# A change to a kernel

A Trainium2 kernel in raw Bass. Each change is traced through the code before it is run; then its result is given, and at the end why.

## The inputs

From the reference program:

~~~python
D_MODEL = 1024
BATCH = 1
SEQ = 512
DEPTH = 1
D_RNN = D_MODEL
RG_HEADS = 4
RG_BLOCK = D_RNN // RG_HEADS
RG_C = 8.0
CONV4_WIDTH = 4
D_CONV = D_MODEL
CONV3_WIDTH = 3
D_FF = ((8 * D_MODEL + 3 * 256 - 1) // (3 * 256)) * 256
PLE_DIM = 256
EPS = 1e-6
IN_SPLITS = (D_RNN, D_RNN, D_CONV, D_CONV, D_CONV, D_MODEL, D_MODEL)
W_IN = sum(IN_SPLITS)
IN_OFFSETS = tuple(int(v) for v in np.cumsum(IN_SPLITS)[:-1])
NEG_INF = -1e30
FORCE_SCORE = 1e9
ROPE_THETA = 500000.0
Q_BLOCK = 128
A_HEADS = 8
A_KV_HEADS = 2
A_HEAD_DIM = 64
A_ROPE_DIM = A_HEAD_DIM // 4
CMP_LEN = 32
CMP_STRIDE = 16
CMP_HIDDEN = 256
SLC_LEN = 64
SLC_TOPK = 16
WINDOW = 512
A_WIDTH = A_HEADS * A_HEAD_DIM
A_KV_WIDTH = A_KV_HEADS * A_HEAD_DIM
B_HEADS = 8
Q_LORA = 256
KV_LORA = 128
B_NOPE = 64
B_ROPE = 32
B_V = 64
B_QK = B_NOPE + B_ROPE
B_WIDTH = B_HEADS * B_V
MIX_WIDTH = A_WIDTH + B_WIDTH
IN_WIDTH = sum(IN_SIZES)
P_HEADS = 8
N_KEYS = 128
N_EXPERTS = N_KEYS * N_KEYS
P_KEY_DIM = 256
P_TOPK = 16
def setup_inputs(seed=0):
    out = dict(first_inputs(seed))
    for name, value in second_inputs(seed + 1).items():
        if name != "x":
            out[name + "_2"] = value
    return out
def setup_inputs(seed=0):
    import zlib
    import numpy as np
    out = dict(_drawn_inputs(seed))
    spreads = {}
    factors = {'b_rg_r': 8.0,
     'b_rg_i': 8.0,
     'g_ple': 6.576,
     'norm1_gain_2': 3.051,
     'nsa_q_gain_2': 8.0,
     'nsa_kc_gain_2': 8.0,
     'nsa_ks_gain_2': 8.0,
     'nsa_kw_gain_2': 8.0,
     'mla_q_lora_gain_2': 5.869,
     'mla_kv_lora_gain_2': 5.195,
     'mla_q_gain_2': 6.182,
     'mla_k_gain_2': 5.782,
     'out_gain_a_2': 5.44,
     'out_gain_b_2': 5.339,
     'norm2_gain_2': 8.0,
     'peer_w_q_2': 5.312,
     'peer_sub_keys_2': 5.328,
     'peer_u_2': 5.869,
     'peer_v_2': 5.294}
    for name, (base, spread) in spreads.items():
        noise = np.random.default_rng([zlib.crc32(name.encode()), seed]).standard_normal(out[name].shape)
        drawn = base * np.exp(spread * noise) if base else spread * noise
        out[name] = __import__('jax').numpy.asarray(drawn.astype(out[name].dtype))
    for name, factor in factors.items():
        out[name] = (out[name] * factor).astype(out[name].dtype)
    return out
~~~

## The kernel

This version passes the check below. Parts that the changes do not touch are left out, as marked.

~~~python
from contextlib import ExitStack
import numpy as np
import concourse.bass as bass
from concourse import mybir
ALU = mybir.AluOpType
# ... lines 6 to 11 stand in the diff
D = 1024
DC = D // P
EPS = 1e-6
HEADS_RG = 4
BLOCK_RG = D // HEADS_RG
# ... lines 17 to 20 left out
A_H, A_G, A_D = 8, 2, 64
A_R = A_H // A_G
A_ROT = 16
CMP_LEN, CMP_STRIDE = 32, 16
N_CMP = (T - CMP_LEN) // CMP_STRIDE + 1
B_H, B_NOPE, B_ROPE, B_V = 8, 64, 32, 64
B_QK = B_NOPE + B_ROPE
Q_LORA = 256
TT = T // P
VW = 2 * A_G * A_D + 3 * A_H
ROPE_THETA = 500000.0
MASKED = -1e30
E_H, E_K, N_KEYS = 8, 16, 128
NEG_HUGE = -3.0e38
# ... lines 35 to 41 stand in the diff
def _columns():
    at = 0
    for name, n in (("g_mix", DC), ("lam", DC), ("conv4_w", 4 * DC), ("conv4_b", DC), ("b_r", DC), ("b_i", DC),
                    ("conv3_w", 3 * DC), ("g_ffn", DC), ("g_ple", DC), ("g_final", DC), ("eps", 1),
# ... lines 46 to 65 left out
U_WQ = U_OUT2 + DC
U_KEYS = U_WQ + 2 * E_H
U_EXP = U_KEYS + 2
N_UNITS = U_EXP
CST = {}
def _cst():
    at = 0
# ... lines 73 to 78 left out
NORMS = [DC, DC, DC, DC, DC, 2, 1, 4, 4, DC]
NB = [sum(NORMS[:n]) for n in range(len(NORMS) + 1)]
# ... lines 81 to 86 left out
class Order:
    def __init__(self, eng, sem):
        self.eng, self.sem, self.base, self.n, self.per = eng, sem, 0, 0, 0
    def __call__(self, ins):
        ins.then_inc(self.sem, 1)
        self.n += 1
        self.eng.wait_ge(self.sem, self.base + self.n)
    def enter(self, i, per):
        self.start, self.per = self.base + self.n, per
        self.base, self.n = i * per + self.start, 0
    def leave(self, passes):
        assert self.n == self.per, self.n
        self.base, self.n = self.start + passes * self.per, 0
def build(nc, xT_in, par_in, pT_in, cst_in, stream, pos_in, u_in, v_in, out):
    with ExitStack() as ctx:
        def sb(name, shape, dt=F32, c=ctx):
            return c.enter_context(nc.sbuf_tensor(name, shape, dt))
        def sem(name):
            return ctx.enter_context(nc.semaphore(name))
        ps = ctx.enter_context(nc.psum_tensor("ps", [P, 8, T], F32))
        ring = sb("ring", [P, RING, UNIT])
        par = sb("par", [P, N_PAR])
# ... lines 109 to 119 stand in the diff
        one = ExitStack()
        merged = sb("merged", [P, DC, T], c=one)
        pw = merged
# ... lines 123 to 162 left out
        v_cur = sb("v_cur", [P, 2, TT, B_V], c=two)
        pr = sb("pr", [P, 3, T], c=two)
        pt = sb("pt", [P, 2, TT, T], c=two)
        st = sb("st", [P, 3, 4], c=two)
# ... lines 167 to 207 stand in the diff
        rsq, rss, rrms, rxn, rrot, rdone = (sem(f"rope_{v}") for v in ("sq", "ss", "rms", "xn", "rot", "done"))
        cur_ready = sem("cur_ready")
        at_s, at_max, at_exp, at_scale, at_t, at_ev, at_pv, at_out = (
            sem(f"at_{v}") for v in ("scores", "max", "exp", "scale", "transposed", "evacuated", "pv", "out"))
        qp_evac, ssq_done, ssq_sqrt, sk_done, sk_evac, rs_ready = (
# ... lines 213 to 222 stand in the diff
        act_order, dve_order = sem("act_order"), sem("dve_order")
        sq_ready, ss_ready, rms_ready, hn_ready = sem("sq_ready"), sem("ss_ready"), sem("rms_ready"), sem("hn_ready")
        z_evac, xc_ready, rg_ready, rg_evac = sem("z_evac"), sem("xc_ready"), sem("rg_ready"), sem("rg_evac")
        th_ready, m2_ready, mlt_ready, a_ready = sem("th_ready"), sem("m2_ready"), sem("mlt_ready"), sem("a_ready")
        chunk_done, sp_exp, sp_ready, sp_abs = sem("chunk_done"), sem("sp_exp"), sem("sp_ready"), sem("sp_abs")
        silu_done, ff_act = sem("silu_done"), sem("ff_act")
        x_add = sem("x_add")
        ple_evac, gate_done = sem("ple_evac"), sem("gate_done")
        out_done = sem("out_done")
        def pc(name, n=1, at=0):
            return par[:, PAR[name] + at:PAR[name] + at + n]
        def cc(name, rows=P):
            a, b = CST[name]
            return cst[0:rows, a:b]
# ... lines 237 to 242 left out
        def _(sp_):
            sp_.dma_start(x[:, :, :], xT_in).then_inc(loaded, 16)
            sp_.dma_start(par[:, :], par_in).then_inc(loaded, 16)
            sp_.dma_start(cst[:, :], cst_in).then_inc(loaded, 16)
            for s in range(RING):
                sp_.dma_start(ring[:, s, :], stream[s, :, :]).then_inc(w_ready[s], 16)
            sp_.dma_start(pT[:, :, :], pT_in).then_inc(loaded, 16)
            sp_.dma_start(posi[:, :], pos_in).then_inc(loaded, 16)
            with sp_.Fori(0, N_UNITS // RING - 1) as i:
                for s in range(RING):
                    sp_.wait_ge(unit_done, i * RING + (s + 1))
                    sp_.dma_start(ring[:, s, :], stream[bass.ds(i * RING + (RING + s), 1), :, :]
                                  .rearrange("a p n -> p (a n)")).then_inc(w_ready[s], 16)
# ... lines 256 to 271 stand in the diff
        def _(pe):
            def need(u, i=None, per=0):
                v = 16 * (u // RING + 1)
                pe.wait_ge(w_ready[u % RING], v if i is None else i * (16 * per // RING) + v)
                return ring[:, u % RING, :]
            def chunk(bank, w, rhs, k0=0, start=True, stop=True, kn=None):
                kn = rhs.shape[1] if kn is None else kn
                for k in range(kn):
                    m = pe.matmul(ps[:, bank, :], w[:, k * P:(k + 1) * P], rhs[:, k0 + k, :],
                                  start=start and k == 0, stop=stop and k == kn - 1)
                return m
            def norm(n):
                for c in range(NORMS[n]):
                    pe.wait_ge(sq_ready, NB[n] + c + 1)
                    m = pe.matmul(ps[:, 7, :], ones, sq[:, c, :], start=c == 0, stop=c == NORMS[n] - 1)
                m.then_inc(ss_ready, 1)
            def residual(u, passes, units):
                rhs = {U_OUT: merged, U_DOWN: act, U_OUT2: oall}[u]
                with pe.Fori(0, passes) as i:
                    for j in range(4 // units):
                        pe.wait_ge(x_add, i * (4 // units) + (X_BASE[u] + j + 1))
                        for h in range(units):
                            w = need(u + j * units + h, i, 4)
                            n = DC if units == 1 else FC // 2
                            chunk(3 + j, w, rhs, k0=h * (FC // 2), kn=n, start=h == 0, stop=h == units - 1)\
                                .then_inc(unit_done, 1)
            pe.wait_ge(loaded, 80)
            norm(0)
            pe.wait_ge(hn_ready, DC)
# ... lines 301 to 422 left out
            def attend(i, units, base):
                per = len(units)
                for s in range(per + 2):
                    if s < per:
# ... lines 427 to 429 left out
                        bank, lo = s % 3, A_D * g
# ... lines 431 to 463 left out
            def output(i, units, u, base):
                per = len(units)
                g, kind, _ = units[u]
                grp = u // TT
                pe.wait_ge(at_ev, i * per + (base + u + 1))
                lo = A_D * g
                first = kind in ("cmp", "mla")
# ... lines 471 to 491 left out
            norm(7)
            norm(8)
            pe.wait_ge(hn_ready, NB[9])
# ... lines 495 to 512 stand in the diff
            for t in range(TT):
                for b in range(4):
                    if n >= 4:
                        pe.wait_ge(sk_evac, 2 * (n - 3))
                    for j in range(4):
                        c = 4 * b + j
                        m = pe.matmul(ps[:, n % 4, j * P:(j + 1) * P], qp[:, c, t * P:(t + 1) * P],
                                      ring[:, (U_KEYS + c // 8) % RING, (c % 8) * P:(c % 8 + 1) * P], start=True, stop=True)
                    m.then_inc(sk_done, 1)
# ... lines 522 to 564 stand in the diff
                for c in range(NORMS[n]):
                    if wait is not None:
                        eng.wait_ge(wait[0], wait[1] + c + 1)
                    if n:
                        eng.wait_ge(ss_ready, n)
                    eng.activation(sq[:, c, :], src[:, at + c, :], ACT.Square).then_inc(sq_ready, 1)
            def rms(n, width=D):
                eng.wait_ge(ss_ready, n + 1)
                if n:
                    eng.wait_ge(hn_ready, NB[n])
                eng.activation(rstd[:, :], ps[:, 7, :], ACT.Sqrt, scale=1.0 / width, bias=pc("eps")).then_inc(rms_ready, 1)
# ... lines 576 to 578 left out
            eng.activation(sp[:, 1, :], sp[:, 0, :], ACT.Exp, scale=-1.0).then_inc(sp_exp, 1)
            rms(0)
            eng.sem_inc(z_evac, Z_BANKS)
            eng.sem_inc(rg_evac, 1)
            eng.wait_ge(sp_ready, 2)
            def z(i, k, func, dst, **kw):
                eng.wait_ge(unit_done, i * 16 + (Z_UNIT[k] + 1))
# ... lines 586 to 688 left out
            def rope_items(i, base, per, rows, src, width, cols=T):
                n = [(i * 2 if i is not None else 0) + (base + j + 1) for j in range(per)]
                for j in range(per):
                    at = bass.ds(i * 2 + j, 1) if i is not None else slice(0, 1)
                    eng.activation(sqt[0:rows, j, 0:cols], src[0:rows, at, 0:cols].rearrange("p a t -> p (a t)"),
                                   ACT.Square).then_inc(rsq, 1)
                for j in range(per):
                    eng.wait_ge(rss, n[j])
                    eng.wait_ge(rdone, n[j])
                    eng.activation(rst[0:rows, j, 0:cols], ps[0:rows, j, 0:cols], ACT.Sqrt, scale=1.0 / width,
                                   bias=par[0:rows, PAR["eps"]:PAR["eps"] + 1]).then_inc(rrms, 1)
# ... lines 700 to 707 left out
            def attend(i, units, base, pvbase):
                per, groups = len(units), len(units) // TT
                for s in range(per + 2):
# ... lines 711 to 718 left out
                    if s >= 2:
# ... lines 720 to 722 left out
                        eng.wait_ge(at_t, i * per + (base + u + 1))
                        if grp >= 2:
                            eng.wait_ge(at_pv, i * groups + (pvbase + grp - 1))
                        if kind == "cmp":
                            eng.activation(pt[0:N_CMP, grp % 2, 0, qt * P:(qt + 1) * P], ps[0:N_CMP, 3 + u % 2, 0:P],
                                           ACT.Copy).then_inc(at_ev, 1)
                        else:
                            eng.activation(pt[:, grp % 2, 0:qt + 1, qt * P:(qt + 1) * P],
                                           ps[:, 3 + u % 2, 0:(qt + 1) * P].rearrange("p (k q) -> p k q", q=P),
                                           ACT.Copy).then_inc(at_ev, 1)
# ... lines 733 to 737 left out
            with eng.Fori(0, B_H // 2) as i:
                attend(i, MLA, S_MLA, A_R * len(NSA) // TT)
                eng.activation(oall[:, bass.ds(i + A_R, 1), :].rearrange("p a t -> p (a t)"), ps[:, 5, :], ACT.Copy)\
                    .then_inc(at_out, 1)
            eng.wait_ge(at_out, 9)
            squares(7, src=oall)
            rms(7, A_H * A_D)
            squares(8, src=oall, at=4)
# ... lines 746 to 757 stand in the diff
            for t in range(TT):
                for b in range(4):
                    eng.wait_ge(sk_done, n + 1)
                    for j in range(2):
# ... lines 762 to 787 stand in the diff
            def scale(n, g, dst, src=x, at=0, g_at=0):
                dve.wait_ge(rms_ready, n + 1)
                step(dve.reciprocal(rstd[:, :], rstd[:, :]))
                for c in range(NORMS[n]):
                    dve.scalar_tensor_tensor(out=dst[:, at + c, :], in0=src[:, at + c, :], scalar=pc(g, at=g_at + c),
                                             in1=rstd[:, :], op0=ALU.mult, op1=ALU.mult).then_inc(hn_ready, 1)
# ... lines 794 to 811 left out
            dve.tensor_scalar(sp[:, 4, :], sp[:, 2, :], RG_C, None, ALU.mult).then_inc(sp_ready, 1)
            dve.tensor_scalar(sp[:, 5, :], sp[:, 2, :], -RG_C, None, ALU.mult).then_inc(sp_ready, 1)
# ... lines 814 to 830 left out
                step(dve.tensor_tensor(prod[:, a, 2:], zb["cc"][:, a, :], zb["cx"][:, a, :], ALU.mult))
                step(dve.tensor_scalar(zb["cc"][:, a, :], prod[:, a, 0:T], pd("conv3_w", c), None, ALU.mult))
# ... lines 833 to 866 left out
            def residual(u, passes, units):
                with dve.Fori(0, passes) as i:
                    for j in range(4 // units):
                        dve.wait_ge(unit_done, i * 4 + (u + (j + 1) * units))
                        xs = x[:, bass.ds(i * (4 // units) + j, 1), :].rearrange("p a t -> p (a t)")
# ... lines 872 to 908 left out
            step(dve.tensor_copy(identb[:, :], cc("ident")))
# ... lines 910 to 924 left out
            def rope_items(i, base, per, rows, src, gain, table, cols=T, sub=None):
                n = [(i * 2 if i is not None else 0) + (base + j + 1) for j in range(per)]
                at = [bass.ds(i * 2 + j, 1) if i is not None else slice(0, 1) for j in range(per)]
# ... lines 928 to 958 left out
            def attend(i, units, base):
                per = len(units)
                for s in range(per + 1):
# ... lines 962 to 967 left out
                    if s >= 1:
# ... lines 969 to 972 left out
                        dve.wait_ge(at_exp, i * per + (base + u + 1))
# ... lines 974 to 978 left out
                        else:
                            col = 2 * P + g * A_R * 3 + ("cmp", "slc", "win").index(kind)
# ... lines 981 to 983 left out
            dve.wait_ge(tok_evac, 2 * TT)
# ... lines 985 to 988 left out
            with dve.Fori(0, B_H // 2) as i:
                step.enter(i, len(MLA))
                attend(i, MLA, S_MLA)
                step.leave(B_H // 2)
            scale(7, "out_gain", oall, src=oall)
            scale(8, "out_gain", oall, src=oall, at=4, g_at=4)
# ... lines 995 to 1002 stand in the diff
                step(dve.match_replace(tmp, vals[:, 0:8], src, NEG_HUGE))
                step(dve.max(vals[:, 8:16], tmp))
                step(dve.max_index(idx[:, 8:16], vals[:, 8:16], tmp))
            bc = [P, E_H, E_K, E_K]
            flat = lambda z: z.rearrange("p a b c -> p (a b c)")
            for i in range(TT):
                dve.wait_ge(sk_evac, i * 8 + 8)
                for h in range(E_H):
                    for k in range(2):
                        src = s_sb[:, slice(i, i + 1), 2 * h + k, :].rearrange("p a n -> p (a n)")
# ... lines 1013 to 1022 left out
                for k in range(2):
# ... lines 1024 to 1027 left out
                    step(dve.tensor_reduce(sel[:, i:i + 1, k, :].rearrange("p a (h k) -> p (a h) k", h=E_H),
                                           oh[:, :, :, :], AX_X, ALU.add))
                dve.wait_ge(tk_exp, i + 1)
                step(dve.tensor_reduce(gs[:, 0, :], ce[:, :, :], AX_X, ALU.add))
                step(dve.reciprocal(gs[:, 1, :], gs[:, 0, :]))
                dve.tensor_tensor(sel[:, i:i + 1, 2, :].rearrange("p a (h k) -> p (a h) k", h=E_H), ce[:, :, :],
# ... lines 1034 to 1052 stand in the diff
                        tok = bass.ds(b * (2 * GB) + j * GB, GB)
                        dve.wait_ge(gx_done, q * (T // GB) + (b * 2 + (j + 1)))
                        dve.tensor_tensor(oh1[:, j, :, :], n1t[:, tok].unsqueeze(1).to_broadcast([P, N_KEYS, GB]),
                                          iota[:, :, :], ALU.is_equal)
                        dve.tensor_tensor(oh2[:, j, 0, :, :], n2q[:, tok].unsqueeze(1).to_broadcast([P, QN, GB]),
                                          iota[:, 0:QN, :], ALU.is_equal).then_inc(oh_eq, 1)
                        dve.wait_ge(oh_eq, q * (T // GB) + (b * 2 + (j + 1)))
                        for k in range(3):
# ... lines 1061 to 1087 stand in the diff
                pool.tensor_copy(q_cur[:, 0, :], qk[:, bass.ds(i, 1), :].rearrange("p a t -> p (a t)")).then_inc(cur_ready, 1)
            pool.wait_ge(rdone, 2 + 7 + 2 * B_H)
            pool.wait_ge(mv_evac, TT)
            with pool.Fori(0, B_H // 2) as i:
                pool.wait_ge(at_out, i + (A_R + 1))
                for h in range(2):
                    for dst, at in ((q_cur, h), (k_cur, B_H + h)):
# ... lines 1095 to 1103 stand in the diff
TWO_PI_PARTS = (6.28125, 0.00193500518798828125, 3.0199159819e-7)
ROUND = 12582912.0
PI_BELOW = 3.1415925
X_BASE = {U_OUT: 0, U_DOWN: 4 + DC, U_GATE: 4 + DC + 2 + DC, U_OUT2: 4 + DC + 2 + DC + DC}
def _feature_major(a):
    return np.ascontiguousarray(a.T.reshape(-1, P, a.shape[0]).transpose(1, 0, 2))
# ... lines 1110 to 1126 left out
def _constants():
# ... lines 1128 to 1143 left out
    for base in (0, A_D):
        a[base:base + A_ROT] = np.tile(inv(A_ROT), 2)
# ... lines 1146 to 1150 left out
def _stream(n):
# ... lines 1152 to 1176 left out
    at = np.cumsum((0, 512, 128, 128, 128, 128, 128, 128, 24, Q_LORA, 128, B_ROPE))
# ... lines 1178 to 1208 left out
def kernel(**inputs):
# ... lines 1210 to 1223 left out
    arrays = {
        "x_in": _feature_major(n["x"][0]), "par_in": np.ascontiguousarray(par),
        "p_in": _feature_major(n["p"][0, 0]), "cst_in": _constants(), "stream_in": _stream(n),
# ... lines 1227 to 1233 stand in the diff
    out = nc.dram_tensor("out", (P, DC, T), F32, kind="ExternalOutput").ap()
    build(nc, *aps, out)
    r = run_bass_kernel_spmd(nc, [arrays], core_ids=[0])
    return np.ascontiguousarray(r.results[0]["out"].transpose(1, 0, 2).reshape(D, T).T)[None]
~~~

## The check

Each version is built for the chip and then run in the instruction-level simulator with its race detector on. The run must end, and the outputs must be finite and agree with the reference within bounds. A version can fail by a data race, a semaphore race, a deadlock, NaN or inf, wrong values, a read of memory that it has not written, or a refusal by the build. The simulator fills memory that was never written with NaN and refuses most reads of bytes that still belong to an earlier tile.

## Change 1, to the kernel above

~~~diff
--- before.py
+++ after.py
@@ -6,6 +6,7 @@
 ACT = mybir.ActivationFunctionType
 F32 = mybir.dt.float32
 BF16 = mybir.dt.bfloat16
+F32R = mybir.dt.float32r
 AX_X = mybir.AxisListType.X
 P = 128
 T = 512
@@ -35,7 +36,12 @@
 assert T // 64 <= 16 and T <= 512
 QN = 32
 GB = 16
-SC = 4
+NQ = N_KEYS // QN
+HB = 4
+E_A = QN
+E_Y = QN // 2
+E_Q = E_A + 2 * E_Y
+EARLY = 24
 RING = 4
 UNIT = FC // 2 * P
 PAR = {}
@@ -109,11 +115,13 @@
         cst = sb("cst", [P, N_CST])
         ones = cst[:, 0:P]
         x = sb("x", [P, DC, T])
-        hn = sb("hn", [P, DC, T])
         rstd = sb("rstd", [P, T])
         identb = sb("identb", [P, P], BF16)
         causalb = sb("causalb", [P, P], BF16)
         cmpb = sb("cmpb", [P, TT, N_CMP], BF16)
+        iota = sb("iota", [P, N_KEYS, GB], BF16)
+        hns = ExitStack()
+        hn = sb("hn", [P, DC, T], c=hns)
         both = ExitStack()
         rope = sb("rope", [P, 4, T], c=both)
         sq = sb("sq", [P, DC, T], c=both)
@@ -167,41 +175,42 @@
         oall = hn
         two.close()
         both.close()
-        three = ExitStack()
-        s_sb = sb("s_sb", [P, TT, 2 * E_H, N_KEYS], c=three)
-        ssq = sb("ssq", [P, TT * E_H], c=three)
-        qs = sb("qs", [P, 2 * E_H, T], c=three)
-        qp = sb("qp", [P, 2 * E_H, T], c=three)
-        three.close()
-        four = ExitStack()
-        s_gone = sb("s_gone", [P, TT, 2 * E_H, N_KEYS], c=four)
-        ssq_gone = sb("ssq_gone", [P, TT * E_H], c=four)
-        tk = sb("tk", [P, 256], c=four)
-        cand = sb("cand", [P, E_K, E_K], c=four)
-        tv = sb("tv", [P, 2, E_H, E_K], c=four)
-        ti = sb("ti", [P, 2, E_H, E_K], mybir.dt.uint32, c=four)
-        tif = sb("tif", [P, 2, E_H, E_K], c=four)
-        cv = sb("cv", [P, E_H, E_K], c=four)
-        ci = sb("ci", [P, E_H, E_K], mybir.dt.uint32, c=four)
-        cm = sb("cm", [P, 2, E_H, E_K], mybir.dt.uint32, c=four)
-        cmf = sb("cmf", [P, 2, E_H, E_K], c=four)
-        ce = sb("ce", [P, E_H, E_K], c=four)
-        oh = sb("oh", [P, E_H, E_K, E_K], c=four)
-        sel = sb("sel", [P, TT, 3, E_H * E_K], c=four)
-        gs = sb("gs", [P, 2, E_H], c=four)
-        four.close()
-        five = ExitStack()
-        gx = sb("gx", [P, QN, T], c=five)
-        vring = sb("vring", [P, 2 * SC, D], c=five)
-        wt = sb("wt", [P, 2 * SC, T], c=five)
-        oh1 = sb("oh1", [P, 2, N_KEYS, GB], BF16, c=five)
-        oh2 = sb("oh2", [P, 2, 4, QN, GB], BF16, c=five)
-        iota = sb("iota", [P, N_KEYS, GB], BF16, c=five)
-        n1t = sb("n1t", [P, T], BF16, c=five)
-        n2q = sb("n2q", [P, T], BF16, c=five)
-        g3 = sb("g3", [P, 3, T], BF16, c=five)
-        gf = sb("gf", [P, 2, T], c=five)
-        five.close()
+        hns.close()
+        ex = ExitStack()
+        spl = sb("spl", [P, 2, 2, D], F32R, c=ex)
+        hh = sb("hh", [P, DC, T], F32R, c=ex)
+        hl = sb("hl", [P, DC, T], F32R, c=ex)
+        ch = ExitStack()
+        qp = sb("qp", [P, 2 * E_H, T], c=ch)
+        fill = sb("fill", [P, EARLY - 16, T], c=ch)
+        s_sb = sb("s_sb", [P, TT, 2 * E_H, N_KEYS], c=ch)
+        ssq = sb("ssq", [P, 2, TT * E_H], c=ch)
+        qs_mem = ExitStack()
+        qs = sb("qs", [P, 4, T], c=qs_mem)
+        qs_mem.close()
+        tk = sb("tk", [P, 256], c=ch)
+        cand = sb("cand", [P, E_K, E_K], c=ch)
+        tv = sb("tv", [P, 2, E_H, E_K], c=ch)
+        ti = sb("ti", [P, 2, E_H, E_K], mybir.dt.uint32, c=ch)
+        tif = sb("tif", [P, 2, E_H, E_K], c=ch)
+        cv = sb("cv", [P, E_H, E_K], c=ch)
+        ci = sb("ci", [P, E_H, E_K], mybir.dt.uint32, c=ch)
+        cm = sb("cm", [P, 2, E_H, E_K], mybir.dt.uint32, c=ch)
+        cmf = sb("cmf", [P, 2, E_H, E_K], c=ch)
+        ce = sb("ce", [P, E_H, E_K], c=ch)
+        oh = sb("oh", [P, E_H, E_K, E_K], c=ch)
+        sel = sb("sel", [P, TT, 3, E_H * E_K], c=ch)
+        gs = sb("gs", [P, 2, E_H], c=ch)
+        ch.close()
+        gb = sb("gb", [P, QN, T], c=ex)
+        wsp = sb("wsp", [P, 2, 2, 2 * T], F32R, c=ex)
+        oh1 = sb("oh1", [P, 2, N_KEYS, GB], BF16, c=ex)
+        oh2 = sb("oh2", [P, 2, 4, QN, GB], BF16, c=ex)
+        n1t = sb("n1t", [P, T], BF16, c=ex)
+        n2q = sb("n2q", [P, T], BF16, c=ex)
+        g3 = sb("g3", [P, 3, T], BF16, c=ex)
+        gf = sb("gf", [P, 2, T], c=ex)
+        ex.close()
         in_evac, tok_evac, blk_ready, hid_ready = sem("in_evac"), sem("tok_evac"), sem("blk_ready"), sem("hid_ready")
         kc_evac, m_done, m_evac, mv_evac = sem("kc_evac"), sem("m_done"), sem("m_evac"), sem("mv_evac")
         rope_ang, rope_ready = sem("rope_ang"), sem("rope_ready")
@@ -213,10 +222,10 @@
             sem(v) for v in ("qp_evac", "ssq_done", "ssq_sqrt", "sk_done", "sk_evac", "rs_ready"))
         tk_sub, tk_exp, sel_ready, selt_done = (sem(v) for v in ("tk_sub", "tk_exp", "sel_ready", "selt_done"))
         oh_eq, n2_next = sem("oh_eq"), sem("n2_next")
-        iota_ready, oh_ready, gx_done, gx_evac, gx_evac2 = (
-            sem(v) for v in ("iota_ready", "oh_ready", "gx_done", "gx_evac", "gx_evac2"))
-        v_ready = [sem(f"v_ready{j}") for j in range(2 * SC)]
-        gelu_done, wt_ready, y_done, y_add = (sem(v) for v in ("gelu_done", "wt_ready", "y_done", "y_add"))
+        iota_ready, oh_ready, gx_done, gx_evac = (sem(v) for v in ("iota_ready", "oh_ready", "gx_done", "gx_evac"))
+        hi_done, lo_done, e_done, hh_ready, hl_ready, hn_used = (sem(v) for v in ("hi_done", "lo_done", "e_done", "hh_ready", "hl_ready", "hn_used"))
+        wh_ready, wl_ready, qs_used, ssq_sum = (sem(v) for v in ("wh_ready", "wl_ready", "qs_used", "ssq_sum"))
+        gelu_done, y_add = sem("gelu_done"), sem("y_add")
         w_ready = [sem(f"w_ready{s}") for s in range(RING)]
         unit_done = sem("unit_done")
         loaded = sem("loaded")
@@ -256,16 +265,19 @@
             for u in range(N_UNITS // RING * RING, N_UNITS):
                 sp_.wait_ge(unit_done, u - RING + 1)
                 sp_.dma_start(ring[:, u % RING, :], stream[u, :, :]).then_inc(w_ready[u % RING], 16)
-            u0 = U_EXP
-            with sp_.Fori(0, N_KEYS // (2 * SC)) as i:
-                for j in range(2 * SC):
-                    sp_.wait_ge(unit_done, i * (2 * SC) + (u0 + j - RING + 1))
-                    sp_.dma_start(ring[:, (u0 + j) % RING, 0:D], u_in[bass.ds(i * (2 * SC) + j, 1), :, :]
-                                  .rearrange("a p n -> p (a n)")).then_inc(w_ready[(u0 + j) % RING], 16)
-                    sp_.wait_ge(y_done, i * (2 * DC) + DC * (j // SC + 1))
-                    sp_.dma_start(vring[:, j, :], v_in[bass.ds(i * (2 * SC) + j, 1), :, :]
-                                  .rearrange("a p n -> p (a n)")).then_inc(v_ready[j], 16)
-            sp_.wait_ge(y_add, 4 + N_KEYS // SC * DC)
+            sp_.wait_ge(unit_done, U_EXP)
+            sp_.sem_inc(lo_done, RING)
+            with sp_.Fori(0, NQ) as q:
+                for first, count, src, half in ((0, E_A, u_in, 0), (E_A, E_Y, v_in, 0), (E_A + E_Y, E_Y, v_in, 1)):
+                    with sp_.Fori(0, count // RING) as i:
+                        for j in range(RING):
+                            sp_.wait_ge(lo_done, q * E_Q + i * RING + (first + j + 1))
+                            if src is u_in:
+                                unit = u_in[bass.ds(q * E_A + i * RING + j, 1), :, :]
+                            else:
+                                unit = v_in[bass.ds(q * (2 * E_Y) + i * RING + (half * E_Y + j), 1), :, :]
+                            sp_.dma_start(ring[:, j, 0:D], unit.rearrange("a p n -> p (a n)")).then_inc(w_ready[j], 16)
+            sp_.wait_ge(y_add, HB + NQ * DC)
             sp_.dma_start(out, x[:, :, :]).then_inc(out_done, 16)
             sp_.wait_ge(out_done, 16)
         @block.tensor
@@ -495,18 +507,19 @@
             residual(U_OUT2, 2, 1)
             norm(9)
             pe.wait_ge(hn_ready, NB[10])
-            for c in range(2 * E_H):
-                w = need(U_WQ + c)
-                if c >= 4:
-                    pe.wait_ge(qp_evac, 2 * (c - 3))
-                chunk(c % 4, w, hn).then_inc(unit_done, 1)
-            pe.wait_ge(qp_evac, 4 * E_H)
-            for t in range(TT):
-                for h in range(E_H):
-                    for k in range(2):
-                        m = pe.matmul(ps[:, 6, t * E_H + h:t * E_H + h + 1], qs[:, 2 * h + k, t * P:(t + 1) * P],
-                                      ones[:, 0:1], start=k == 0, stop=k == 1)
-            m.then_inc(ssq_done, 1)
+            for c in range(2 * E_H + 1):
+                if c < 2 * E_H:
+                    w = need(U_WQ + c)
+                    if c >= 4:
+                        pe.wait_ge(qp_evac, 2 * (c - 3))
+                    chunk(c % 4, w, hn).then_inc(unit_done, 1)
+                if c:
+                    pe.wait_ge(qp_evac, 2 * c)
+                    for t in range(TT):
+                        col = (c - 1) % 2 * TT * E_H + t * E_H + (c - 1) // 2
+                        m = pe.matmul(ps[:, 6, col:col + 1], qs[:, (c - 1) % 4, t * P:(t + 1) * P], ones[:, 0:1],
+                                      start=True, stop=True)
+                    m.then_inc(qs_used, 1)
             need(U_KEYS)
             need(U_KEYS + 1)
             n = 0
@@ -522,43 +535,66 @@
                     n += 1
             pe.wait_ge(sk_evac, 32)
             pe.sem_inc(unit_done, 2)
-            for t in range(TT):
-                pe.wait_ge(sel_ready, t + 1)
-                for k in range(3):
-                    m = pe.transpose(ps[:, k, t * P:(t + 1) * P], sel[:, t, k, :], cc("ident"))
-            m.then_inc(selt_done, 1)
-            pe.wait_ge(selt_done, 1)
-            pe.sem_inc(y_done, 2 * DC)
-            with pe.Fori(0, N_KEYS // QN) as q:
+            pe.sem_inc(hn_used, 1)
+            def split_products(bank, w, k0, kn, n, high, low, first, last):
+                for k in range(kn):
+                    for part, rhs in ((0, high), (0, low), (1, high)):
+                        m = pe.matmul(ps[:, bank, :], w[:, part, k0 + k * n:k0 + k * n + P], rhs(k),
+                                      start=first and k == 0 and part == 0 and rhs is high,
+                                      stop=last and k == kn - 1 and part == 1)
+                return m
+            def experts_in(q):
+                with pe.Fori(0, E_A // 4) as i:
+                    for j in range(4):
+                        pe.wait_ge(lo_done, q * E_Q + i * 4 + (RING + j + 1))
+                        pe.wait_ge(gelu_done, q * E_A + i * 4 + (j + 1))
+                        split_products(j, spl[:, j % 2, :, :], 0, DC, P, lambda k: hh[:, k, :], lambda k: hl[:, k, :],
+                                       True, True).then_inc(e_done, 1)
+            def spread(q):
                 with pe.Fori(0, T // GB // 2) as b:
-                    pe.wait_ge(y_add, q * (QN // SC * DC) + 4)
                     for j in range(2):
-                        blkn = (q * (T // GB) + b * 2) + (j + 1)
-                        pe.wait_ge(oh_ready, blkn)
-                        pe.wait_ge(gx_evac if j == 0 else gx_evac2, (q * (T // GB // 2) + b) + 1)
+                        pe.wait_ge(oh_ready, q * (T // GB) + b * 2 + (j + 1))
+                        pe.wait_ge(gx_evac, q * (T // GB) + b * 2 + (j + 1))
                         for t in range(GB):
                             for k in range(3):
                                 m = pe.matmul(ps[:, 4 + j, t * QN:(t + 1) * QN], oh1[:, j, :, t], oh2[:, j, 1 + k, :, t],
                                               start=k == 0, stop=k == 2)
                         m.then_inc(gx_done, 1)
-                with pe.Fori(0, QN // (2 * SC)) as i:
-                    pe.wait_ge(gx_evac, q * (T // GB // 2) + (T // GB // 2 + 1))
-                    pe.wait_ge(gx_evac2, q * (T // GB // 2) + (T // GB // 2 + 1))
-                    sc = (q * (QN // (2 * SC)) + i)
-                    for j in range(2 * SC):
-                        pe.wait_ge(w_ready[(U_EXP + j) % RING], sc * (2 * SC // RING * 16) + 16 * ((U_EXP + j) // RING + 1))
-                        pe.wait_ge(gelu_done, sc * (2 * SC) + (j + 1))
-                        chunk(j % SC, ring[:, (U_EXP + j) % RING, :], hn).then_inc(unit_done, 1)
-                    for h in range(2):
-                        for j in range(SC):
-                            pe.wait_ge(v_ready[SC * h + j], sc * 16 + 16)
-                        pe.wait_ge(wt_ready, sc * (2 * SC) + (SC * (h + 1) + 1))
-                        for c in range(DC):
-                            pe.wait_ge(y_add, sc * (2 * DC) + (h * DC + c + 1))
-                            for j in range(SC):
-                                m = pe.matmul(ps[:, 4 + c % 4, :], vring[:, SC * h + j, c * P:(c + 1) * P],
-                                              wt[:, SC * h + j, :], start=j == 0, stop=j == SC - 1)
-                            m.then_inc(y_done, 1)
+            def experts_out(q):
+                for half in range(2):
+                    def unit(i, j, first, last):
+                        e = q * E_Q + i * 4 + (E_A + half * E_Y + j)
+                        pe.wait_ge(lo_done, e + (RING + 1))
+                        pe.wait_ge(wl_ready, q * (2 * E_Y) + i * 4 + (half * E_Y + j + 1))
+                        for k in range(2):
+                            for c in range(HB):
+                                m = split_products(4 + c, spl[:, j % 2, :, :], k * HB * P + c * P, 1, P,
+                                                   lambda _: wsp[:, j % 2, 0, k * T:(k + 1) * T],
+                                                   lambda _: wsp[:, j % 2, 1, k * T:(k + 1) * T],
+                                                   first and k == 0, last and k == 1)
+                        m.then_inc(e_done, 1)
+                    pe.wait_ge(gx_evac, q * (T // GB) + (T // GB + 2)) if half == 0 else None
+                    pe.wait_ge(y_add, q * DC + (half * HB + HB))
+                    for j in range(4):
+                        unit(0, j, j == 0, False)
+                    with pe.Fori(1, E_Y // 4 - 1) as i:
+                        for j in range(4):
+                            unit(i, j, False, False)
+                    for j in range(4):
+                        unit(E_Y // 4 - 1, j, False, j == 3)
+            pe.wait_ge(hl_ready, DC)
+            experts_in(0)
+            for t in range(TT):
+                pe.wait_ge(sel_ready, t + 1)
+                for k in range(3):
+                    m = pe.transpose(ps[:, 4 + k, t * P:(t + 1) * P], sel[:, t, k, :], cc("ident"))
+            m.then_inc(selt_done, 1)
+            spread(0)
+            experts_out(0)
+            with pe.Fori(1, NQ) as q:
+                experts_in(q)
+                spread(q)
+                experts_out(q)
         @block.scalar
         def _(eng):
             def squares(n, wait=None, src=x, at=0):
@@ -746,12 +782,17 @@
             rms(8, B_H * B_V)
             squares(9, (x_add, X_BASE[U_OUT2] + 4))
             rms(9)
+            for c in range(DC):
+                eng.wait_ge(hn_ready, NB[9] + c + 1)
+                eng.activation(hh[:, c, :], hn[:, c, :], ACT.Copy).then_inc(hh_ready, 1)
             for c in range(2 * E_H):
                 eng.wait_ge(unit_done, U_WQ + c + 1)
                 eng.activation(qp[:, c, :], ps[:, c % 4, :], ACT.Copy).then_inc(qp_evac, 1)
-                eng.activation(qs[:, c, :], ps[:, c % 4, :], ACT.Square).then_inc(qp_evac, 1)
-            eng.wait_ge(ssq_done, 1)
-            eng.activation(ssq[:, :], ps[:, 6, 0:TT * E_H], ACT.Sqrt, scale=1.0 / (2 * N_KEYS), bias=pc("eps"))\
+                if c >= 4:
+                    eng.wait_ge(qs_used, c - 3)
+                eng.activation(qs[:, c % 4, :], ps[:, c % 4, :], ACT.Square).then_inc(qp_evac, 1)
+            eng.wait_ge(ssq_sum, 1)
+            eng.activation(ssq[:, 0, :], ssq[:, 0, :], ACT.Sqrt, scale=1.0 / (2 * N_KEYS), bias=pc("eps"))\
                 .then_inc(ssq_sqrt, 1)
             eng.wait_ge(rs_ready, 1)
             n = 0
@@ -762,26 +803,66 @@
                         h = 2 * b + j
                         eng.activation(s_sb[:, t, 2 * h:2 * h + 2, :].rearrange("p a n -> p (a n)"),
                                        ps[:, n % 4, j * 256:(j + 1) * 256], ACT.Copy,
-                                       scale=ssq[:, t * E_H + h:t * E_H + h + 1]).then_inc(sk_evac, 1)
+                                       scale=ssq[:, 0, t * E_H + h:t * E_H + h + 1]).then_inc(sk_evac, 1)
                     n += 1
-            for t in range(TT):
+            eng.wait_ge(sk_evac, 2 * 4 * TT)
+            eng.sem_inc(gelu_done, 4)
+            def weights(t):
                 eng.wait_ge(tk_sub, t + 1)
                 eng.activation(ce[:, :, :], ce[:, :, :], ACT.Exp).then_inc(tk_exp, 1)
-            eng.wait_ge(selt_done, 1)
-            eng.sem_inc(gelu_done, SC)
-            eng.sem_inc(gx_evac2, 1)
-            with eng.Fori(0, N_KEYS // QN) as q:
-                eng.wait_ge(wt_ready, q * QN + 1)
-                with eng.Fori(0, T // GB // 2) as b:
-                    eng.wait_ge(gx_done, q * (T // GB) + (b * 2 + 4))
-                    eng.activation(gx[:, :, bass.ds(b * (2 * GB) + GB, GB)],
-                                   ps[:, 5, :].rearrange("p (t n) -> p n t", n=QN), ACT.Copy).then_inc(gx_evac2, 1)
-                with eng.Fori(0, QN // (2 * SC)) as i:
-                    sc = q * (QN // (2 * SC)) + i
-                    for j in range(2 * SC):
-                        eng.wait_ge(unit_done, sc * (2 * SC) + (U_EXP + j + 1))
-                        eng.wait_ge(y_done, sc * (2 * DC) + DC * (j // SC + 1))
-                        eng.activation(wt[:, j, :], ps[:, j % SC, :], ACT.Gelu_apprx_tanh).then_inc(gelu_done, 1)
+            def high(e, j):
+                eng.wait_ge(w_ready[j % RING], e * (16 // RING) + (16 * (U_EXP // RING + 1) - j % RING * (16 // RING)))
+                eng.wait_ge(e_done, e + 1)
+                eng.activation(spl[:, j % 2, 0, :], ring[:, j % RING, 0:D], ACT.Copy).then_inc(hi_done, 1)
+            def gelus(q, i0, i1):
+                with eng.Fori(i0, i1) as i:
+                    for j in range(4):
+                        eng.wait_ge(e_done, q * E_Q + i * 4 + (2 + j + 1))
+                        high(q * E_Q + i * 4 + (j + 2), j + 2)
+                        eng.activation(gb[:, bass.ds(i * 4 + j, 1), :].rearrange("p a t -> p (a t)"), ps[:, j, :],
+                                       ACT.Gelu_apprx_tanh).then_inc(gelu_done, 1)
+            def w_high(at, j):
+                eng.activation(wsp[:, j % 2, 0, :], gb[:, at, :].rearrange("p a t -> p (a t)"), ACT.Copy)\
+                    .then_inc(wh_ready, 1)
+            def outs(q, last):
+                eng.wait_ge(gx_evac, q * (T // GB) + (T // GB + 2))
+                w_high(slice(0, 2), 0)
+                w_high(slice(2, 4), 1)
+                for half in range(2):
+                    e0 = E_A + half * E_Y
+                    with eng.Fori(0, E_Y // 4 - 1) as i:
+                        for j in range(4):
+                            eng.wait_ge(e_done, q * E_Q + i * 4 + (e0 + 2 + j + 1))
+                            high(q * E_Q + i * 4 + (e0 + j + 2), j + 2)
+                            w_high(bass.ds(i * 8 + (2 * (j + 2)), 2), j)
+                    for j in range(4):
+                        e = q * E_Q + (e0 + E_Y - 4 + j)
+                        eng.wait_ge(e_done, e + 3)
+                        if not (last and half == 1 and j >= 2):
+                            high(e + 2, j + 2)
+                        if j < 2:
+                            w_high(slice(QN - 4 + 2 * j, QN - 2 + 2 * j), j)
+                        elif half == 0:
+                            w_high(slice(2 * j - 4, 2 * j - 2), j)
+            eng.wait_ge(hn_used, 1)
+            eng.wait_ge(hl_ready, DC)
+            eng.sem_inc(e_done, 2)
+            for j in range(2):
+                high(j, j)
+            gelus(0, 0, 3)
+            weights(0)
+            gelus(0, 3, EARLY // 4)
+            weights(1)
+            eng.wait_ge(sel_ready, 2)
+            gelus(0, EARLY // 4, E_A // 4)
+            weights(2)
+            weights(3)
+            outs(0, False)
+            with eng.Fori(1, NQ - 1) as q:
+                gelus(q, 0, E_A // 4)
+                outs(q, False)
+            gelus(NQ - 1, 0, E_A // 4)
+            outs(NQ - 1, True)
         @block.vector
         def _(dve):
             step = Order(dve, dve_order)
@@ -995,8 +1076,11 @@
             dve.sem_inc(x_add, 4)
             residual(U_OUT2, 2, 1)
             scale(9, "norm2", hn)
+            dve.wait_ge(qs_used, 2 * E_H)
+            step(dve.tensor_copy(ssq[:, :, :].rearrange("p a n -> p (a n)"), ps[:, 6, 0:2 * TT * E_H]))
+            dve.tensor_tensor(ssq[:, 0, :], ssq[:, 0, :], ssq[:, 1, :], ALU.add).then_inc(ssq_sum, 1)
             dve.wait_ge(ssq_sqrt, 1)
-            dve.reciprocal(ssq[:, :], ssq[:, :]).then_inc(rs_ready, 1)
+            dve.reciprocal(ssq[:, 0, :], ssq[:, 0, :]).then_inc(rs_ready, 1)
             def top16(vals, idx, src, tmp):
                 step(dve.max(vals[:, 0:8], src))
                 step(dve.max_index(idx[:, 0:8], vals[:, 0:8], src))
@@ -1034,19 +1118,17 @@
                                   gs[:, 1, :].unsqueeze(2).to_broadcast([P, E_H, E_K]), ALU.mult).then_inc(sel_ready, 1)
                 dve.wait_ge(sel_ready, i + 1)
             dve.wait_ge(selt_done, 1)
-            step(dve.tensor_copy(n1t[:, :], ps[:, 0, :]))
-            step(dve.tensor_copy(n2q[:, :], ps[:, 1, :]))
-            step(dve.tensor_copy(g3[:, 0, :], ps[:, 2, :]))
-            step(dve.tensor_tensor(gf[:, 0, :], ps[:, 2, :], g3[:, 0, :], ALU.subtract))
+            step(dve.tensor_copy(n1t[:, :], ps[:, 4, :]))
+            step(dve.tensor_copy(n2q[:, :], ps[:, 5, :]))
+            step(dve.tensor_copy(g3[:, 0, :], ps[:, 6, :]))
+            step(dve.tensor_tensor(gf[:, 0, :], ps[:, 6, :], g3[:, 0, :], ALU.subtract))
             step(dve.tensor_copy(g3[:, 1, :], gf[:, 0, :]))
             step(dve.tensor_tensor(gf[:, 1, :], gf[:, 0, :], g3[:, 1, :], ALU.subtract))
             step(dve.tensor_copy(g3[:, 2, :], gf[:, 1, :]))
             dve.sem_inc(gx_done, 2)
-            dve.sem_inc(gx_evac, 1)
-            dve.sem_inc(wt_ready, 1)
-            dve.sem_inc(y_add, 4)
+            dve.sem_inc(gx_evac, 2)
+            dve.sem_inc(y_add, HB)
             dve.wait_ge(iota_ready, 1)
-            NQ = N_KEYS // QN
             with dve.Fori(0, NQ) as q:
                 with dve.Fori(0, T // GB // 2) as b:
                     for j in range(2):
@@ -1061,27 +1143,30 @@
                             o = dve.tensor_tensor(oh2[:, j, 1 + k, :, :], oh2[:, j, 0, :, :],
                                                   g3[:, k, tok].unsqueeze(1).to_broadcast([P, QN, GB]), ALU.mult)
                         o.then_inc(oh_ready, 1)
-                    dve.wait_ge(gx_done, q * (T // GB) + (b * 2 + 3))
-                    dve.tensor_copy(gx[:, :, bass.ds(b * (2 * GB), GB)], ps[:, 4, :].rearrange("p (t n) -> p n t", n=QN))\
-                        .then_inc(gx_evac, 1)
+                    for j in range(2):
+                        g = gb[:, :, bass.ds(b * (2 * GB) + j * GB, GB)]
+                        dve.wait_ge(gelu_done, q * E_A + (4 + E_A))
+                        dve.wait_ge(gx_done, q * (T // GB) + (b * 2 + (2 + j + 1)))
+                        dve.tensor_tensor(g, g, ps[:, 4 + j, :].rearrange("p (t n) -> p n t", n=QN), ALU.mult)\
+                            .then_inc(gx_evac, 1)
                 dve.wait_ge(oh_ready, q * (T // GB) + T // GB)
                 dve.tensor_scalar(n2q[:, :], n2q[:, :], -float(QN), None, ALU.add).then_inc(n2_next, 1)
-                with dve.Fori(0, QN // (2 * SC)) as i:
-                    dve.wait_ge(n2_next, q + 1)
-                    dve.wait_ge(gx_evac, q * (T // GB // 2) + (T // GB // 2 + 1))
-                    dve.wait_ge(gx_evac2, q * (T // GB // 2) + (T // GB // 2 + 1))
-                    sc = q * (QN // (2 * SC)) + i
-                    for j in range(2 * SC):
-                        dve.wait_ge(gelu_done, sc * (2 * SC) + (SC + j + 1))
-                        dve.tensor_tensor(wt[:, j, :], wt[:, j, :],
-                                          gx[:, bass.ds(i * (2 * SC) + j, 1), :].rearrange("p a t -> p (a t)"), ALU.mult)\
-                            .then_inc(wt_ready, 1)
-                    for c in range(2 * DC):
-                        dve.wait_ge(y_done, sc * (2 * DC) + (2 * DC + c + 1))
-                        dve.tensor_tensor(x[:, c % DC, :], x[:, c % DC, :], ps[:, 4 + c % 4, :], ALU.add)\
-                            .then_inc(y_add, 1)
+                for half in range(2):
+                    with dve.Fori(0, E_Y // 4) as i:
+                        dve.wait_ge(n2_next, q + 1)
+                        for j in range(4):
+                            dve.wait_ge(wh_ready, q * (2 * E_Y) + i * 4 + (half * E_Y + j + 1))
+                            dve.tensor_tensor(wsp[:, j % 2, 1, :],
+                                              gb[:, bass.ds(i * 8 + 2 * j, 2), :].rearrange("p a t -> p (a t)"),
+                                              wsp[:, j % 2, 0, :].bitcast(F32), ALU.subtract).then_inc(wl_ready, 1)
+                    for c in range(HB):
+                        dve.wait_ge(e_done, q * E_Q + (2 + E_A + (half + 1) * E_Y))
+                        xs = x[:, half * HB + c, :]
+                        dve.tensor_tensor(xs, xs, ps[:, 4 + c, :], ALU.add).then_inc(y_add, 1)
         @block.gpsimd
         def _(pool):
+            pool.iota(iota[:, :, :], pattern=[[1, N_KEYS], [0, GB]], base=0, channel_multiplier=0,
+                      allow_small_or_imprecise_dtypes=True).then_inc(iota_ready, 1)
             pool.wait_ge(rdone, 2 + 7)
             with pool.Fori(0, A_R) as i:
                 pool.wait_ge(at_out, i + 1)
@@ -1095,9 +1180,14 @@
                         pool.tensor_copy(dst[0:B_QK, h, :], mqk[:, bass.ds(i * 2 + at, 1), :].rearrange("p a t -> p (a t)"))\
                             .then_inc(cur_ready, 1)
                     pool.tensor_copy(v_cur[:, h, :, :], vm[:, :, bass.ds(i * (2 * B_V) + h * B_V, B_V)]).then_inc(cur_ready, 1)
-            pool.wait_ge(selt_done, 1)
-            pool.iota(iota[:, :, :], pattern=[[1, N_KEYS], [0, GB]], base=0, channel_multiplier=0,
-                      allow_small_or_imprecise_dtypes=True).then_inc(iota_ready, 1)
+            for c in range(DC):
+                pool.wait_ge(hh_ready, c + 1)
+                pool.tensor_tensor(hl[:, c, :], hn[:, c, :], hh[:, c, :].bitcast(F32), ALU.subtract).then_inc(hl_ready, 1)
+            with pool.Fori(0, NQ * E_Q // RING) as i:
+                for j in range(RING):
+                    pool.wait_ge(hi_done, i * RING + (j + 1))
+                    pool.tensor_tensor(spl[:, j % 2, 1, :], ring[:, j, 0:D], spl[:, j % 2, 0, :].bitcast(F32),
+                                       ALU.subtract).then_inc(lo_done, 1)
 S_NSA = 0
 S_MLA = A_R * A_G * 3 * TT
 TWO_PI = 6.283185307179586
@@ -1227,7 +1317,8 @@
         "pos_in": np.ascontiguousarray(np.broadcast_to(n["positions_2"].astype(np.int32), (P, T))),
         "u_in": np.ascontiguousarray(n["peer_u_2"][0].reshape(N_KEYS, N_KEYS, DC, P).transpose(1, 3, 2, 0)
                                      .reshape(N_KEYS, P, D)),
-        "v_in": np.ascontiguousarray(n["peer_v_2"][0].reshape(N_KEYS, N_KEYS, D).transpose(1, 0, 2)),
+        "v_in": np.ascontiguousarray(n["peer_v_2"][0].reshape(N_KEYS, NQ, E_Y, 2, 2, HB * P).transpose(1, 4, 2, 0, 3, 5)
+                                     .reshape(NQ * 2 * E_Y, P, D)),
     }
     nc = bacc.Bacc("TRN2", target_bir_lowering=False, num_devices=1)
     aps = [nc.dram_tensor(k, a.shape, mybir.dt.from_np(a.dtype), kind="ExternalInput").ap() for k, a in arrays.items()]
~~~

### Trace

1. Hunks in order.
- Constants: `F32R`; `NQ`=4, `HB`=4, `E_A`=32, `E_Y`=16, `E_Q`=64, `EARLY`=24.
- SBUF: `iota` becomes permanent; `hn` gets its own stack; the stacks three to five become `ex`, with `ch` inside it.
- Semaphores: `hi_done`, `lo_done`, `e_done`, `hh_ready`, `hl_ready`, `hn_used`, `wh_ready`, `wl_ready`, `qs_used`, `ssq_sum` are new; `y_done`, `wt_ready`, `v_ready`, `gx_evac2` go.
- SP: u and v units go through `ring`.
- PE: `qs` sums in bank 6; experts in banks 0-3; spread in 4-5; outputs in 4-7.
- ACT: `hh`, `spl` high parts, gelu into `gb`, `wsp` high parts. DVE: the `gb` product, `wsp` low parts, x adds. Pool: `iota` early, `hl`, `spl` low parts. Host: `v_in` packing.

2. Overlays, KiB from the start of `hn`: `spl` 0-16 (exactly `hn`), `hh` 16-32, `hl` 32-48, `qp` 48-80, `fill` 80-96, `s_sb` 96-128, small tiles from 128. Against them `gb` 48-112, `wsp` 112-128, `oh1` 128-136, `oh2` 136-144, then `n1t`, `n2q`, `g3`, `gf` to 153. With `iota` 4 that is 157. The old hn+five was 16+141=157, so this end does not grow. The earlier stacks rise by 4 KiB; their total cannot be formed from the printed lines.

3. Is `spl` written while `hn` is read? PE's reads end with `unit_done`, which ACT waits for per column block. Pool's reads end at `eng.wait_ge(hl_ready, DC)`, which also covers the `hh` copies. Closed. `hh` lies on `sq`, but `hn_ready` follows `rms_ready`, which follows `ss_ready` of the last reader.

4. q phase. At c=4 PE needs `qp_evac` 2, so unit 0 has left bank 0. Then it waits 8, which is unit 3 squared. ACT at c=4 needs `qs_used` 1, the reader of `qs[0]`. At c=16 PE waits for 32. Columns are (c-1)%2*32 + t*8 + (c-1)//2, 64 in all, and DVE copies 64 and adds the halves. Each single-shot `start=True` clears bits, not data, as the Trainium skill's PSUM page states. DVE waits for `qs_used` 16 before `tk` overlays `qs`.

5. Ring. `lo_done` starts at 4. The DMA of unit n waits n+1, so units to n-4 are finished by Pool, which itself followed ACT's high read. Unit 4 waits 5, meaning unit 0. The last, unit 255, waits 256, meaning 252 units, 0..251. The earlier ring contents end at `unit_done` U_EXP.

6. Does ACT see the right load? For e=4m+j the wait is 16*(U_EXP//4+1+m). This fits if U_EXP is a multiple of 4. Otherwise the low slots already hold one more load and the first wait passes early. The lines giving `U_OUT2` are left out, so this is not decided here; the SP code uses slot j directly, which agrees with the multiple.

7. `spl` slots. `e_done` starts at 2. `high(e)` waits e+1: units to e-2 are done, so slot e%2 is free of PE, and PE followed Pool. PE's unit e waits `lo_done` e+5. `gelus` raises units 2..33; outs raise 34..49 and 50..65; the last trip omits two. With `high(0)` and `high(1)` that totals 256, the count of Pool's `spl` subtractions. Units 64 and 65 are the next q's 0 and 1.

8. Banks 0-3: `gelu_done` starts at 4 after `sk_evac` 32. In-unit n waits n+1, so gelu n-4 is done.

9. Early gelus. Units 0..23 land on `qp` and `fill`; all score matmuls were waited for through `sk_done`. Units 24..31 land on `s_sb` t=0,1, behind `eng.wait_ge(sel_ready, 2)`. `wsp` lands on t=2,3, behind the full `gx_evac`. The counts fit exactly: 24 times 2 KiB reaches 96.

10. Can ACT's `weights` stall the chain? DVE needs only `sk_evac` and `tk_exp` for the top-k. PE stops at the transposes for `sel_ready` 3 and 4, which need `weights(2)` and `weights(3)`; ACT reaches those after 32 gelus, needing PE's finished in-units, the ring loads and `sel_ready` 2, which needs `weights(0)` and `weights(1)`, both placed before that wait. `high(32)` and `high(33)` have loads available. No cycle.

11. Spread. `gx_evac` and `gx_done` start at 2. Block n waits `gx_evac` n+1, so block n-2 has left; DVE waits `gx_done` n+3 for block n. The product waits `gelu_done` 32q+36, all gelus of q. One PSUM operand: legal.

12. The old `y_add` wait in the spread loop is gone. Does spread(1) overwrite banks 4-5 before the x adds read them? PE waits `oh_ready` 33, raised by a DVE instruction queued behind those adds. The Trainium skill states that DVE is strict FIFO. The intervening equality and multiply instructions, and the `oh_eq` wait, stand between. Closed.

13. Outputs. Half 0 waits `gx_evac` 32q+34 and `y_add` 8q+4; half 1 waits 8q+8. DVE adds after `e_done` 64q+50 and 64q+66. w_high: 2 initial, units 2..13, 14, 15, then 0, 1 of half 1: 32 per q. Slot reuse waits e+3, PE done with e. `wl_ready` indices match. Start occurs only in unit 0, k=0, part 0 high; stop in unit 15, k=1, part 1. SP ends at 4+32=36.

14. Does gelu of q+1 overwrite `gb` early? It waits for PE unit 0 of q+1, which follows every out unit and so every `wl_ready`. Closed.

15. `v_in`: axes (n1,q,e,k,half,d) become (q,half,e,n1,k,d). Row q*32+half*16+e and column k*512+c*128 match both the DMA and the slices. The three products keep the high-low cross terms, so accuracy should be near fp32.

16. Seeded semaphores: ACT's 2 on `e_done`, SP's 4 on `lo_done` and DVE's 2 on `gx_done` each precede, through a data chain, the first increment by the other engine. `hh`, `hl`, `spl` and `wsp` are written as F32R before PE reads them; subtractions read them through `bitcast(F32)`.

17. No fault follows from the printed lines. The riskiest new access is ACT writing `gb` 24..31 over live scores, closed by `eng.wait_ge(sel_ready, 2)`. The residual risks are the alignment of U_EXP and the 4 KiB added to earlier stacks. A pass is forecast.

Verdict before the run: it passes the check (chance of passing: 71 in 100).

### Result

The version passed the check.

## Why change 1 passed

A near version failed with a data race:

~~~text
RaceCondition: Single-core race (core 0)
WRITE(spl) without proper synchronization with prior op READ(hn) which is Pool instruction #35, but this WRITE is only synchronized with Pool instructions through #34.
Prior Instruction I-9010 :  PL TensorTensor wait:S[hh_ready]>=1 out=[dt.float32r@hl_set:[[4096, 128], [1, 512]]] in=[dt.float32@hn_set:[[4096, 128], [1, 512]], dt.float32@hh_set:[[4096, 128], [1, 512]]] op=AluOpType.subtract  update:S[hl_ready]++1
Current Instruction I-4947 : ACT Activation wait:S[e_done]>=1 out=[dt.float32r@spl_set:[[4096, 128], [1, 1024]]] in=[dt.float32@ring_set:[[5632, 128], [1, 1024]], 0, 1, 0] func=ActivationFunctionType.Copy  update:S[hi_done]++1
~~~

From that version to this one:

~~~diff
--- before.py
+++ after.py
@@ -846,4 +846,5 @@
                             w_high(slice(2 * j - 4, 2 * j - 2), j)
             eng.wait_ge(hn_used, 1)
+            eng.wait_ge(hl_ready, DC)
             eng.sem_inc(e_done, 2)
             for j in range(2):
~~~

The easiest break is the reuse of `hn`. `hns.close()` frees its 16 KiB and `spl` takes exactly that place, while three engines still read `hn`. PE's projection reads end in `unit_done`, which ACT awaits. ACT's own reads are the `hh` copies. Pool reads `hn` in `pool.tensor_tensor(hl[:, c, :], hn[:, c, :], ...)`.

`eng.wait_ge(hn_used, 1)` does not cover Pool: PE raises `hn_used` after `sk_evac` 32, before its own `pe.wait_ge(hl_ready, DC)`. The `e_done` that the first `high` needs is seeded by ACT itself, and the `w_ready` chain runs through SP and `unit_done`. Only `eng.wait_ge(hl_ready, DC)` places all eight subtractions before ACT writes `spl`.

The near version lacks that line alone. Its message names ACT I-4947 writing `spl` on `e_done`>=1 against Pool I-9010 reading `hn` on `hh_ready`>=1, so it is the first of the eight. `high(0)` writes 4 KiB, which covers blocks 0 and 1 of `hn`. The rule that a write must be synchronized with another engine's prior read of the same bytes comes from the message; the Trainium skill likewise states that engines run in parallel and synchronize only through semaphores. The near version on a chip: not run.

The trace in hindsight. The forecast was right. Step 3 decided it: with `spl` placed on `hn` in step 2, it named Pool's reads and quoted the very line that the near version lacks.

One false detail stands in step 3: "`hh` lies on `sq`". `rope` (8 KiB) is declared between `hn` and `sq`, so `hh` at 16-32 covers `rope` at 16-24 and only the first half of `sq`, which spans 24-40. The closure is unaffected for the half on `sq`; the end of `rope`'s reads was not traced.

Step 17 named `gb` over the scores as riskiest; the near run shows the `hn` reuse break.

Steps 2 and 6 rested on left-out lines. In the build and simulator, the result settles the space for 4 KiB more in earlier stacks, and finds no early pass of the ring wait.

To carry over. When a buffer's bytes are handed to a new tile, list every engine that still reads the old one and find a wait for each: here a semaphore raised by PE did not cover Pool's reads.
